# A change to a kernel

A Trainium2 kernel in raw Bass. Each change is traced through the code before it is run; then its result is given, and at the end why.

## The inputs

From the reference program:

~~~python
D_MODEL = 1024
BATCH = 1
SEQ = 2048
DEPTH = 1
DEC_BATCH = 8
DEC_SEQ = 4
PAST_LEN = 16384
PAGE_SIZE = 128
MIX_W = D_MODEL
MLSTM_W = MIX_W // 2
NH_M = 4
DV = MLSTM_W // NH_M
DK = DV // 2
CONV_CH = MIX_W - MLSTM_W
CONV_W = 3
D_FF = ((8 * D_MODEL + 3 * 256 - 1) // (3 * 256)) * 256
PLE_DIM = 256
CHUNK = 64
GATE_CAP = 15.0
EPS = 1e-6
PROJ_W = 2 * NH_M * DK + MLSTM_W + 2 * NH_M + MLSTM_W + 3 * CONV_CH
kernel_name = "hymba_mlstm_shortconv_decode_step"
_drawn_inputs = setup_inputs
def setup_inputs(seed: int = 0) -> dict:
    key = jax.random.key(seed)
    ks = jax.random.split(key, 24)
    nrm = jax.random.normal
    f32 = jnp.float32
    d = {}
    d["x_prompt"] = nrm(ks[0], (BATCH, SEQ, D_MODEL), f32)
    d["x_sample"] = nrm(ks[1], (DEC_BATCH, DEC_SEQ, D_MODEL), f32)
    d["p_prompt"] = nrm(ks[2], (DEPTH, BATCH, SEQ, PLE_DIM), f32)
    d["p_sample"] = nrm(ks[3], (DEPTH, DEC_BATCH, DEC_SEQ, PLE_DIM), f32)
    d["state_C"] = 0.5 * nrm(ks[4], (DEPTH, DEC_BATCH, NH_M, DK, DV), f32)
    d["state_n"] = 0.5 * nrm(ks[5], (DEPTH, DEC_BATCH, NH_M, DK), f32)
    d["state_m"] = 1.0 + 0.5 * nrm(ks[6], (DEPTH, DEC_BATCH, NH_M), f32)
    d["state_conv"] = nrm(ks[7], (DEPTH, DEC_BATCH, CONV_W - 1, CONV_CH), f32)
    d["g_mix"] = 1.0 + 0.02 * nrm(ks[8], (DEPTH, D_MODEL), f32)
    d["w_in"] = nrm(ks[9], (DEPTH, D_MODEL, PROJ_W), f32) * D_MODEL ** -0.5
    d["b_ig"] = 0.1 * nrm(ks[10], (DEPTH, NH_M), f32)
    d["b_fg"] = 3.0 + 0.1 * nrm(ks[11], (DEPTH, NH_M), f32)
    d["g_mh"] = 1.0 + 0.02 * nrm(ks[12], (DEPTH, MLSTM_W), f32)
    d["conv_w"] = nrm(ks[13], (DEPTH, CONV_W, CONV_CH), f32) * CONV_W ** -0.5
    d["w_out"] = nrm(ks[14], (DEPTH, MIX_W, D_MODEL), f32) * MIX_W ** -0.5
    d["g_ffn"] = 1.0 + 0.02 * nrm(ks[15], (DEPTH, D_MODEL), f32)
    d["w_gate"] = nrm(ks[16], (DEPTH, D_MODEL, D_FF), f32) * D_MODEL ** -0.5
    d["w_up"] = nrm(ks[17], (DEPTH, D_MODEL, D_FF), f32) * D_MODEL ** -0.5
    d["w_down"] = nrm(ks[18], (DEPTH, D_FF, D_MODEL), f32) * D_FF ** -0.5
    d["w_ple"] = nrm(ks[19], (DEPTH, PLE_DIM, D_MODEL), f32) * PLE_DIM ** -0.5
    d["g_ple"] = 1.0 + 0.02 * nrm(ks[20], (DEPTH, D_MODEL), f32)
    d["w_pg"] = nrm(ks[21], (DEPTH, D_MODEL, D_MODEL), f32) * D_MODEL ** -0.5
    d["g_final"] = 1.0 + 0.02 * nrm(ks[22], (D_MODEL,), f32)
    return d
def setup_inputs(seed=0):
    import zlib
    import numpy as np
    out = dict(_drawn_inputs(seed))
    spreads = {}
    factors = {'g_mh': 8.0, 'g_ffn': 5.001, 'g_ple': 7.965, 'g_final': 2.823}
    for name, (base, spread) in spreads.items():
        noise = np.random.default_rng([zlib.crc32(name.encode()), seed]).standard_normal(out[name].shape)
        drawn = base * np.exp(spread * noise) if base else spread * noise
        out[name] = __import__('jax').numpy.asarray(drawn.astype(out[name].dtype))
    for name, factor in factors.items():
        out[name] = (out[name] * factor).astype(out[name].dtype)
    return out
~~~

## The kernel

This version passes the check below. Parts that the changes do not touch are left out, as marked.

~~~python
from contextlib import ExitStack
import concourse.bass as bass
from concourse import mybir
ALU = mybir.AluOpType
ACT = mybir.ActivationFunctionType
F32 = mybir.dt.float32
F32R = mybir.dt.float32r
BF16 = mybir.dt.bfloat16
P = 128
D = 1024
KC = D // P
NH, DK, DV = 4, 64, 128
PAIRS = NH // 2
DFF = 2816
FFP = DFF // (2 * P)
# ... lines 16 to 18 left out
NB_S, NT_S = 8, 4
TS = NB_S * NT_S
SEQ = 2048
TW = 704
NW_ = TW // 2
# ... lines 24 to 31 left out
RING = 5
# ... lines 33 to 39 left out
PRODUCTS = ("P1", "P6", "P5", "P7", "P2", "P4", "P3")
FOUR_PRODUCTS = ("P1", "P7", "P5", "P6", "P2", "P4", "P3")
FIRST_PRODUCTS = ("P1", "P5", "P2", "P6", "P7", "P4", "P3")
WEIGHT_OF = {"P1": "A11", "P2": "A12", "P3": "S4", "P4": "A22", "P5": "S1", "P6": "S2", "P7": "S3"}
# ... lines 44 to 50 stand in the diff
class Super:
    def __init__(self, n):
        self.n = n
        self.sample = n == 2
        self.T = TW - TS if self.sample else TW
        self.N = self.T // 2
# ... lines 57 to 60 left out
        self.blocks = [slice(b * self.N, (b + 1) * self.N) for b in range(2)]
# ... lines 62 to 68 left out
                self.events[base + 8 * c + m] = (kind, c)
        self.chunks = [c for m, (kind, c) in sorted(self.events.items()) if kind == "scores"]
    def event(self, m, kind):
# ... lines 72 to 78 stand in the diff
        self.prepared, self.kept, self.loaded = prepared, kept, loaded
def build(nc, x_prompt, x_sample, p_prompt, p_sample, state_C, state_n, state_m, state_conv, g_mix, w_in,
          b_ig, b_fg, g_mh, conv_w, w_out, g_ffn, w_gate, w_up, w_down, w_ple, g_ple, w_pg, g_final,
# ... lines 82 to 84 left out
    stored_x = [nc.dram_tensor(f"stored_x{n}", (P, KC, TW), F32, kind="Internal").ap() for n in range(3)]
    SLOT = TW * 4
    origin = (nc.sbuf_base + 31) // 32 * 32
    def at(name, shape, dt, offset):
        return nc.alloc_sbuf_tensor_at(name, shape, dt, offset=offset)
# ... lines 90 to 93 left out
    qraw = at("qraw", [P, 7, 4, NW_], F32, origin + 30 * SLOT)
    R0 = origin + 44 * SLOT
    R = at("R", [P, KC, TW], F32, R0)
    hid = at("hid", [P, 2, 4, TW], F32R, R0)
    phi = at("phi", [P, 2, TW], F32R, R0)
    plo = at("plo", [P, 2, TW], F32R, R0 + 2 * SLOT)
    R23 = at("R23", [P, 4, NW_], F32, R0 + 2 * SLOT)
    R45 = at("R45", [P, 4, NW_], F32, R0 + 4 * SLOT)
    R67 = at("R67", [P, 4, NW_], F32, R0 + 6 * SLOT)
# ... lines 103 to 110 left out
    Rz = at("Rz", [P, 4, NW_], F32, z0)
# ... lines 112 to 119 left out
    mix0 = w0 + 20480 + RING * 4096
# ... lines 121 to 124 left out
    hn = at("hn", [P, NH, P], F32, mix0 + 7200)
    qz = at("qz", [P, NH, P], F32, mix0 + 9248)
    qwz = at("qwz", [P, NH, P], F32, mix0 + 11296)
    batch_t = at("batch_t", [P, NB_S, TS], F32, mix0 + 13344)
    pair_rows = at("pair_rows", [NH, PAIRS, P], F32, mix0 + 12288)
    xs = [at(f"xs{p}", [P, D], F32, mix0 + p * 4096) for p in range(2)]
    y_rows = [at(f"y_rows{p}", [P, D], F32, mix0 + p * 4096) for p in range(2)]
# ... lines 132 to 141 stand in the diff
    ess = at("ess", [P, TW], F32, mix0 + 11264)
    mixq = at("mixq", [P, 4, NW_], F32, mix0)
    mixr = at("mixr", [P, 4, NW_], F32, mix0 + 8448)
    cursor = [mix0 + 14848]
# ... lines 146 to 192 left out
        q.X, q.U = wide[q.n % 2], wide[1 - q.n % 2]
    def source(q, st, i):
# ... lines 195 to 201 left out
        if st == "out":
            if i == 5:
                return Rz[:, :, 0:q.N]
# ... lines 205 to 211 stand in the diff
    w_in_v, w_out_v, w_gate_v, w_up_v, w_down_v, w_ple_v, w_pg_v = (
        by_k(w[0]) for w in (w_in, w_out, w_gate, w_up, w_down, w_ple, w_pg))
    raws, entries, raw_end, raw_landed, sums_at = [], [], [], [], {}
# ... lines 215 to 259 left out
    def add_plain(src, ks, width, per):
        r, buf = add_raw([(slice(0, ks * width), src)])
        v = buf[:, 0:ks * width].rearrange("p (k n) -> p k n", k=ks)
        for j, (k, n) in enumerate(per):
            add_entry(r, v[:, k, n], 0, j == 0)
        raw_end.append(n_prepared[0])
    def banks_of(st, i):
# ... lines 267 to 270 left out
        if st == "up":
            return (3, 4, 5)
        if i == 0:
            return (0, 1, 2, 3, 4)
        return (0, 1, 2, 3) if FOUR else (3, 4, 5) if i % 2 else (0, 1, 2)
# ... lines 276 to 281 stand in the diff
            if i == 0:
                add_plain(w_in_v[:, :, COL_G:COL_G + P], 8, P, [(slice(0, 4), slice(0, P)), (slice(4, 8), slice(0, P))])
        for i in range(4):
            add_pair(q.n, w_out_v, 256 * i, product_order("out", i))
        add_plain(w_ple_v[:, :, :], 2, D, [(ALL2, slice(256 * n, 256 * n + 256)) for n in range(4)])
# ... lines 287 to 313 stand in the diff
        if st == "in" and q == 0:
            return None
        return operand_end[(q - (st == "in"), BEFORE[st], i)]
    with ExitStack() as ctx:
        bank = [ctx.enter_context(nc.psum_tensor(f"bank{b}", [P, 512], F32)) for b in range(8)]
        def sem(name):
            return ctx.enter_context(nc.semaphore(name))
        gmix_in, consts_in, consts_made = sem("gmix_in"), sem("consts_in"), sem("consts_made")
        landed = [sem("landed_even"), sem("landed_odd")]
        parts_kept, parts_loaded = [sem(f"parts_kept{j}") for j in range(4)], [sem(f"parts_loaded{j}") for j in range(4)]
# ... lines 324 to 330 stand in the diff
        x_sq, x_root, x_stored = sem("x_sq"), sem("x_root"), sem("x_stored")
        rows_g, lf_abs, lf_soft, softcap, rows_made, rows_exp, parts_clear, parts_made = (
            sem(n) for n in ("rows_g", "lf_abs", "lf_soft", "softcap", "rows_made", "rows_exp", "parts_clear", "parts_made"))
        v_ready, staged_q, staged_qw = sem("v_ready"), sem("staged_q"), sem("staged_qw")
        sq_done, root_in, root_done, sigmoided = sem("sq_done"), sem("root_in"), sem("root_done"), sem("sigmoided")
        z_made, conv_made, gated, merged = sem("z_made"), sem("conv_made"), sem("gated"), sem("merged")
        states_in, batch_queries, batch_keys, states_made = (
            sem("states_in"), sem("batch_queries"), sem("batch_keys"), sem("states_made"))
        p_in, reload0, reload1, p_hi, p_lo = sem("p_in"), sem("reload0"), sem("reload1"), sem("p_hi"), sem("p_lo")
        x_out, res_sq, res_sum, res_mean, res_root = (sem(n) for n in ("x_out", "res_sq", "res_sum", "res_mean", "res_root"))
        e_sq, e_sum, e_mean, e_root, e_done = (sem(n) for n in ("e_sq", "e_sum", "e_mean", "e_root", "e_done"))
        silu_done, h_raw, h_hi, h_lo, x3 = (sem(n) for n in ("silu_done", "h_raw", "h_hi", "h_lo", "x3"))
        sig_done, x4 = sem("sig_done"), sem("x4")
        gain_in, y_sq, y_root, y_made = sem("gain_in"), sem("y_sq"), sem("y_root"), sem("y_made")
        y_out = [sem(f"y_out{p}") for p in range(3)]
        small_out, cs_out = sem("small_out"), sem("cs_out")
        rows_in, rows_split, rows_joined = sem("rows_in"), sem("rows_split"), sem("rows_joined")
# ... lines 348 to 352 left out
        def last_read_of(q, i):
            return drained[(q, "in", i, "P2")], drained[(q, "in", i, "P3")]
        @block.tensor
        def _(pe):
            n_free, n_full, n_prod, n_entry = [0] * 8, [0] * 8, [0], [0]
            pe.wait_ge(consts_made, 1)
            def take(b):
                if n_free[b]:
                    pe.wait_ge(free[b], n_free[b])
                n_free[b] += 1
                return free[b], n_free[b]
            def filled(key, b, last):
                n_full[b] += 1
                last.then_inc(full[b], 1)
                written[key], drained[key] = (full[b], n_full[b]), (free[b], n_free[b])
            def multiplied(key, b, last):
                n_prod[0] += 1
                last.then_inc(prod, 1)
# ... lines 371 to 386 left out
            def pair(q, st, i, after, base):
# ... lines 388 to 395 left out
                for j, name in enumerate(order):
                    e, bk, op = n_entry[0], home[name], OPERAND_OF[name]
                    hi = whi[e % RING][:, :].rearrange("p (k n) -> p k n", k=4)
# ... lines 399 to 412 left out
            def gates(q):
# ... lines 414 to 416 left out
                hi = [whi[(e + n) % RING][:, :].rearrange("p (k n) -> p k n", k=4) for n in range(2)]
# ... lines 418 to 428 left out
            def plain(key, e, ks, n, bk, mh, ml):
                entry_ready(e)
                take(bk)
                width = 512 // ks
                hi = whi[e % RING][:, :].rearrange("p (k n) -> p k n", k=ks)
                lo = wlo[e % RING][:, :].rearrange("p (k n) -> p k n", k=ks)
                N = mh[0].shape[-1]
                for k in range(ks):
                    cols_ = slice(n * P, (n + 1) * P)
                    last = three(bank[bk][:, 0:N], hi[:, k, cols_], lo[:, k, cols_], mh[k], ml[k], k == 0, k == ks - 1)
                multiplied(key, bk, last)
                entry_end[e] = n_prod[0]
# ... lines 441 to 667 left out
            def ffn_after(q):
                def after(s):
# ... lines 670 to 672 left out
                    if s == 24:
                        pe.wait_ge(e_root, 2 * (q.n + 1))
                        for b in range(2):
# ... lines 676 to 698 stand in the diff
                        nxt = supers[q.n + 1]
                        if 5 <= s <= 15 and s % 2:
# ... lines 701 to 717 left out
            for q in supers:
# ... lines 719 to 725 left out
                for p in range(FFP):
                    pair(q, "gate", p, ffn_after(q), 14 * p)
# ... lines 728 to 735 stand in the diff
            q = supers[2]
            pe.wait_ge(x4, 8 * 3)
# ... lines 738 to 740 left out
        def _(sp):
# ... lines 742 to 808 left out
            def small_output(n):
                sp.wait_ge(*drained[("ST", 2, 4)])
                sp.wait_ge(rows_joined, 3)
                if n == 0:
                    dst, src = conv_sample[0].rearrange("b w c -> (b w) c"), s1[0:16, :, :].rearrange("r x c -> r (x c)")
                elif n == 1:
                    dst, src = conv_prompt[0, 0], s1[16:18, :, :].rearrange("r x c -> r (x c)")
                elif n == 2:
                    dst, src = n_sample[0].rearrange("b h d -> b (h d)"), s2[0:NB_S, 0:2, :].rearrange("b j d -> b (j d)")
                elif n == 3:
                    dst, src = n_prompt.rearrange("l b h d -> (l b) (h d)"), s2[0:1, 2:4, :].rearrange("b j d -> b (j d)")
                elif n == 4:
                    dst, src = C_prompt[0, 0].rearrange("(j hh) d e -> (hh d) j e", hh=2), state[:, :, 0:DV]
                elif n == 5:
                    dst, src = m_prompt[0, 0].rearrange("(h a) -> h a", a=1), carry[:, :]
                else:
                    dst, src = m_sample[0].rearrange("b h -> h b"), m_out[:, :]
# ... lines 826 to 879 left out
        def _(act):
# ... lines 881 to 886 left out
            def ahead():
                e = n_hi[0]
                n_hi[0] += 1
                if e >= len(entries):
                    return
                w = entries[e]
                if e >= RING:
                    act.wait_ge(prod, entry_end[e - RING])
                    before = entries[e - RING].kept
                    if before:
                        act.wait_ge(parts_kept[before % 4], 16 * ((before + 3) // 4))
                if w.loaded:
                    act.wait_ge(parts_kept[w.loaded % 4], 16 * ((w.loaded + 3) // 4))
                    act.dma_start(wring[e % RING][:, :].bitcast(F32), weight_parts[w.loaded - 1])\
                        .then_inc(parts_loaded[w.loaded % 4], 16)
                    return
                if w.first:
                    act.wait_ge(landed[w.raw % 2], raw_landed[w.raw])
                if w.total:
                    act.wait_ge(sums, w.total)
# ... lines 907 to 918 stand in the diff
            def pair(q, st, i, corner, after, base, func=ACT.Copy):
                n, a = PAIR_NO[(q.n, st, i)], banks_of(st, i)[0]
                for j, name in enumerate(product_order(st, i)):
                    ahead()
                    if name == "P1":
# ... lines 924 to 926 left out
                        nc.scalar.activation(t1[n % 2][:, 0:q.N], bank[a][:, 0:q.N], ACT.Copy).then_inc(free[a], 1)
                    if name == "P2" and corner is not None:
                        act.wait_ge(*written[(q.n, st, i, "P2")])
                        nc.scalar.activation(corner, bank[a][:, 0:q.N], func).then_inc(free[a], 1)
# ... lines 931 to 937 left out
            def x_evict(q, t, bk, m):
                t0, n = q.tiles[t]
                act.wait_ge(*written[("x", q.n, t, m)])
                nc.scalar.activation(R[:, 4 * m:4 * m + 4, t0:t0 + n], bank[bk][:, 0:4 * n].rearrange("p (c t) -> p c t", c=4),
                                     ACT.Copy).then_inc(free[bk], 1)
# ... lines 943 to 1061 left out
            def res_square(q, i):
# ... lines 1063 to 1066 left out
                nc.scalar.activation(sq[:, :, 0:q.T], q.X[:, 2 * i:2 * i + 2, 0:q.T], ACT.Square).then_inc(res_sq, 1)
            def p_high(q, g):
# ... lines 1069 to 1073 left out
                for m in range(2):
                    t0, n = q.tiles[2 * g + m]
                    src = bank[bk][:, 256 * m:256 * m + 256].rearrange("p (c n) -> p c n", c=2)[:, :, 0:n]
                    nc.scalar.activation(phi[:, :, t0:t0 + n], src, ACT.Copy).then_inc(p_hi, 1)
# ... lines 1078 to 1088 left out
            def embedding(q):
                for k in range(16):
# ... lines 1091 to 1096 left out
                    nc.scalar.activation(q.U[:, k // 2, q.blocks[k % 2]], bank[bk][:, 0:q.N], ACT.Copy).then_inc(free[bk], 1)
                    if k == 12:
                        high_of(q, "ffn", 0)
            def e_square(q, x):
                act.wait_ge(*drained[(q.n, "ple", 15)])
                if x:
                    act.wait_ge(e_sum, 8 * q.n + 2 * x)
                nc.scalar.activation(esq[:, :, 0:q.T], q.U[:, 2 * x:2 * x + 2, 0:q.T], ACT.Square).then_inc(e_sq, 1)
# ... lines 1105 to 1117 stand in the diff
                        high_of(q, "ffn", HIGHS["ffn"][2 + s])
# ... lines 1119 to 1125 stand in the diff
                        act.wait_ge(*drained[(q.n, "gate", p, "P4")])
                        nc.scalar.activation(sl[:, 1, 0:q.T], sl[:, 1, 0:q.T], ACT.Silu).then_inc(silu_done, 1)
                return after
            def up_after(q, p):
                def after(s):
                    if s == 0:
# ... lines 1132 to 1137 stand in the diff
            def pg_after(q, i):
                def after(j):
                    s = 7 * i + j
                    if i == 0 and j < 4:
                        high_of(q, "pg", HIGHS["pg"][3 + j])
# ... lines 1143 to 1146 left out
                    if j == 6:
                        act.wait_ge(*drained[(q.n, "pg", i, "P4")])
# ... lines 1149 to 1156 left out
                    if 6 <= s <= 16 and s % 2 == 0:
                        if s == 6:
                            act.wait_ge(low, LOW[(q.n, "pg", 3)])
# ... lines 1160 to 1167 left out
            def late_sigmoid(q, i):
                act.wait_ge(*drained[(q.n, "pg", i, "P3")])
                nc.scalar.activation(sg[:, 0, q.blocks[1]], sg[:, 0, q.blocks[1]], ACT.Sigmoid).then_inc(sig_done, 1)
# ... lines 1171 to 1181 left out
            for q in supers:
                for i in range(IN_PAIRS):
                    pair(q, "in", i, in_corner(q, i), in_after(q), 7 * i)
                    if i == 0:
                        ahead()
                        ahead()
                high_of(q, "out", 1)
                for i in range(4):
                    pair(q, "out", i, None, out_after(q), 7 * i)
                embedding(q)
                high_of(q, "ffn", 4)
# ... lines 1193 to 1212 stand in the diff
                if q.n < 2:
                    for i in (6, 3, 2):
                        high_of(supers[q.n + 1], "in", i)
# ... lines 1216 to 1219 left out
        def _(dve):
# ... lines 1221 to 1224 left out
            add, sub, mul = ALU.add, ALU.subtract, ALU.mult
# ... lines 1226 to 1231 left out
            def ahead():
                e = n_sum[0]
                n_sum[0] += 1
                for name, r, v, where, turn in sums_at.get(e, ()):
                    if name == "S1":
                        dve.wait_ge(landed[r % 2], raw_landed[r])
                        if "S1" in before:
                            dve.wait_ge(lo_done, entries[before["S1"]].prepared)
                            dve.wait_ge(sums, entries[before["S2"]].total)
                        nc.vector.tensor_tensor(s1[:, :, :], v["A21"], v["A22"], add).then_inc(sums, 1)
                    elif name == "S2":
                        if "S2" in before:
                            dve.wait_ge(lo_done, entries[before["S2"]].prepared)
                            dve.wait_ge(sums, entries[before["S4"]].total)
                        dve.wait_ge(sums, turn["S1"])
                        nc.vector.tensor_tensor(s2[:, :, :], s1[:, :, :], v["A11"], sub).then_inc(sums, 1)
                    elif name == "S3":
                        dve.wait_ge(sums, turn["S1"])
                        nc.vector.tensor_tensor(v["A21"], v["A11"], v["A21"], sub).then_inc(sums, 1)
                    else:
                        dve.wait_ge(lo_done, entries[where["A11"]].prepared)
                        dve.wait_ge(sums, max(turn["S2"], turn["S3"]))
                        nc.vector.tensor_tensor(v["A11"], v["A12"], s2[:, :, :], sub).then_inc(sums, 1)
                    before[name] = where[name]
            def low_of(q, st, i):
                dve.wait_ge(high, HIGH[(q.n, st, i)])
                nc.vector.tensor_tensor(qlo[:, i, :, 0:q.N], source(q, st, i), qhi[:, i, :, 0:q.N], sub).then_inc(low, 1)
# ... lines 1259 to 1332 left out
            def x_evict(q, t, bk):
                t0, n = q.tiles[t]
                dve.wait_ge(*written[("x", q.n, t, 1)])
                nc.vector.tensor_copy(R[:, 4:8, t0:t0 + n], bank[bk][:, 0:4 * n].rearrange("p (c t) -> p c t", c=4))\
                    .then_inc(free[bk], 1)
            def x_normed(q, half, b):
                blk, bk = q.blocks[b], 6 + b
# ... lines 1340 to 1345 left out
            def in_part(q, part):
                N, c = q.N, q.blocks
                if part == "B11":
                    x_normed(q, 0, 0).then_inc(src_ready, 1)
                if part == "T1":
                    link(x_normed(q, 0, 1))
                    made(q, "in", 0)
                    nc.vector.tensor_tensor(R[:, 0:4, c[1]], R[:, 0:4, c[1]], R[:, 0:4, c[0]], sub).then_inc(src_ready, 1)
                if part == "B22":
                    x_normed(q, 1, 1).then_inc(src_ready, 1)
                    made(q, "in", 2)
                    dve.sem_inc(free[7], 1)
                if part == "B21":
                    x_normed(q, 1, 0).then_inc(src_ready, 1)
                    made(q, "in", 1)
                    dve.sem_inc(free[6], 1)
                if part == "T2":
                    made(q, "in", 4, 2)
                    nc.vector.tensor_tensor(mixq[:, :, 0:N], R[:, 4:8, c[1]], R[:, 0:4, c[1]], sub).then_inc(src_ready, 1)
                if part == "T3":
                    free_operand(q, "in", 6)
                    made(q, "in", 5)
                    nc.vector.tensor_tensor(qraw[:, 6, :, 0:N], mixq[:, :, 0:N], R[:, 0:4, c[0]], sub).then_inc(src_ready, 1)
                if part == "T4":
                    free_operand(q, "in", 3)
                    made(q, "in", 5)
                    nc.vector.tensor_tensor(qraw[:, 3, :, 0:N], R[:, 4:8, c[0]], mixq[:, :, 0:N], sub).then_inc(src_ready, 1)
            def t_sums(q, st, which):
                c = q.blocks
                if st == "out":
                    b11, t1_, b21, b22, t2_ = q.U[:, 0:4, c[0]], q.U[:, 0:4, c[1]], q.U[:, 4:8, c[0]], q.U[:, 4:8, c[1]], Rz
# ... lines 1377 to 1383 stand in the diff
                    nc.vector.tensor_tensor(t2_, b22, t1_, sub).then_inc(src_ready, 1)
                if which == 6:
# ... lines 1386 to 1392 stand in the diff
            def y_gained(q, t, banks, dst):
                n, no = q.tiles[t][1], y_tile_no(q.n, t)
                dve.wait_ge(y_root, no + 1)
                for m, bk in enumerate(banks):
                    nc.vector.scalar_tensor_tensor(dst[0:n, m * 512:(m + 1) * 512], bank[bk][0:n, :], y_roots[0:n, no % 3:no % 3 + 1],
                                                   gain_row[0:n, m * 512:(m + 1) * 512], mul, mul).then_inc(free[bk], 1)
            def gate_bias(q):
                for b in range(2):
                    dve.wait_ge(*written[(q.n, "gates", b)])
                    nc.vector.tensor_scalar(G[0:2 * NH, q.blocks[b]], bank[6 + b][0:2 * NH, 0:q.N], bias8[:, 0:1], None, add)\
                        .then_inc(free[6 + b], 1)
# ... lines 1404 to 1406 left out
            def row_masks(q):
                dve.wait_ge(low2, LOW2[(q.n, "in")])
# ... lines 1409 to 1414 left out
            def gate_logs(q):
                T = q.T
                dve.wait_ge(lf_soft, q.n + 1)
                for b in range(2):
                    nc.vector.scalar_tensor_tensor(LF[0:NH, q.blocks[b]], bank[5 + 2 * b][0:NH, 0:q.N], 0.0, EM[0:NH, q.blocks[b]],
                                                   ALU.min, sub).then_inc(free[5 + 2 * b], 1)
# ... lines 1421 to 1676 left out
            def f_normed(q, half, b, dst):
                blk = q.blocks[b]
# ... lines 1679 to 1684 left out
            def embedding(q):
# ... lines 1686 to 1690 left out
                f_normed(q, 0, 0, R45).then_inc(src_ready, 1)
                link(f_normed(q, 0, 1, mixq))
                made(q, "ffn", 0)
                nc.vector.tensor_tensor(mixq[:, :, 0:q.N], mixq[:, :, 0:q.N], R45[:, :, 0:q.N], sub).then_inc(src_ready, 1)
                low_of(q, "ffn", 0)
                f_normed(q, 1, 0, mixr).then_inc(src_ready, 1)
                made(q, "ffn", 1)
                dve.sem_inc(free[3], 1)
                low_of(q, "ffn", 4)
                free_operand(q, "ffn", 2)
                f_normed(q, 1, 1, qraw[:, 2]).then_inc(src_ready, 1)
                made(q, "ffn", 2)
                dve.sem_inc(free[4], 1)
                t_sums(q, "ffn", 5)
            def e_add(q, x):
                dve.wait_ge(e_sq, 4 * q.n + x + 1)
                for c in range(2):
                    if x == 0 and c == 0:
                        nc.vector.tensor_copy(ess[:, 0:q.T], esq[:, 0, 0:q.T]).then_inc(e_sum, 1)
                    else:
                        dve.wait_ge(e_sum, 8 * q.n + 2 * x + c)
                        nc.vector.tensor_tensor(ess[:, 0:q.T], ess[:, 0:q.T], esq[:, c, 0:q.T], add).then_inc(e_sum, 1)
            def e_normed(q, b, cs):
# ... lines 1714 to 1716 left out
                for c in cs:
                    u = q.U[:, c, q.blocks[b]]
                    nc.vector.scalar_tensor_tensor(u, u, gple[:, c:c + 1], bank[bk][:, 0:q.N], mul, mul).then_inc(e_done, 1)
# ... lines 1720 to 1731 stand in the diff
                        low_of(q, "ffn", (1, 5, 6, 3)[s])
                        if s < 2:
                            t_sums(q, "ffn", (6, 3)[s])
                    if s == 0 and p:
                        hidden_low(q, p - 1, 0)
# ... lines 1737 to 1741 left out
            def up_after(q, p):
                def after(s):
                    if p == 0 and s in (3, 5):
                        e_add(q, (s - 3) // 2)
                    if p == 1 and s == 1:
# ... lines 1747 to 1752 stand in the diff
            def up_corner(q, p):
                def corner(c, b):
                    if (c, b) == (1, 1):
                        dve.wait_ge(silu_done, 2 * FFP * q.n + 2 * p + 1)
                    if (c, b) == (0, 0):
                        dve.wait_ge(*drained[(q.n, "gate", p, "P2")])
# ... lines 1759 to 1789 stand in the diff
                dve.wait_ge(sig_done, no)
                if c == 0:
                    dve.wait_ge(*drained[(q.n, "pg", i, "P2")])
                if i == 0 and c:
                    dve.wait_ge(e_done, 16 * (q.n + 1))
                link(nc.vector.tensor_tensor(g, g, q.U[:, 2 * i + c, 0:q.T], mul))
                x = q.X[:, 2 * i + c, 0:q.T]
                nc.vector.tensor_tensor(x, x, g, add).then_inc(x4, 1)
# ... lines 1798 to 1837 left out
            for q in supers:
# ... lines 1839 to 1848 left out
                low_of(q, "out", 1)
                t_sums(q, "out", 6)
                for i in range(4):
                    pair(q, "out", i, lambda c, b: q.X[:, 2 * i + c, q.blocks[b]], add, out_corner(q, i), out_after(q), 7 * i, x_out)
                embedding(q)
# ... lines 1854 to 1867 stand in the diff
                gated_add(q, 3, 1)
                gated_add(q, 3, 0)
# ... lines 1870 to 1881 left out
        def _(pool):
# ... lines 1883 to 1903 left out
            def ahead():
                e = n_lo[0]
                n_lo[0] += 1
                if e >= len(entries):
                    return
                w = entries[e]
                if not w.prepared:
                    return
                n_low[0] = w.prepared
                pool.wait_ge(hi_done, w.prepared)
                k = w.src.shape[1]
                v = "p (k n) -> p k n"
                nc.gpsimd.tensor_tensor(wlo[e % RING][:, :].rearrange(v, k=k), w.src, whi[e % RING][:, :].rearrange(v, k=k),
                                        ALU.subtract).then_inc(lo_done, 1)
            def low_of(q, st):
                pool.wait_ge(high, HIGH[(q.n, st, 2)])
                if st == "ffn":
                    pool.wait_ge(src_ready, SOURCE[(q.n, "ffn", 5)])
                nc.gpsimd.tensor_tensor(qlo[:, 2, :, 0:q.N], source(q, st, 2), qhi[:, 2, :, 0:q.N], ALU.subtract).then_inc(low2, 1)
# ... lines 1923 to 2000 left out
            def in_after(q):
                def after(s):
                    if s == 2:
                        low_of(q, "in")
                    if s == 4:
                        pool.wait_ge(low, LOW[(q.n, "in", 3)])
                        pool.wait_ge(low2, LOW2[(q.n, "in")])
# ... lines 2008 to 2027 left out
            def pair(after, base):
                for j in range(7):
                    ahead()
# ... lines 2031 to 2043 stand in the diff
                        roots_of_x(supers[q.n + 1])
                return after
            for e in range(AHEAD):
                ahead()
            roots_of_x(supers[0])
            for q in supers:
# ... lines 2050 to 2056 left out
                for k in range(4):
                    ahead()
                    if k == 1:
                        inverse_means(q, res_mean, res_root)
# ... lines 2061 to 2067 stand in the diff
                        ahead()
                        inverse_means(q, e_mean, e_root)
                        for k in range(5):
# ... lines 2071 to 2077 stand in the diff
            q = supers[2]
            for t in range(NTILE):
                root_of_y(q, t)
INS = ["x_prompt", "x_sample", "p_prompt", "p_sample", "state_C", "state_n", "state_m", "state_conv", "g_mix", "w_in",
       "b_ig", "b_fg", "g_mh", "conv_w", "w_out", "g_ffn", "w_gate", "w_up", "w_down", "w_ple", "g_ple", "w_pg", "g_final"]
OUTS = [("y_prompt", (1, SEQ, D)), ("y_sample", (NB_S, NT_S, D)), ("C_prompt", (1, 1, NH, DK, DV)),
# ... lines 2084 to 2101 left out
~~~

## The check

Each version is built for the chip and then run in the instruction-level simulator with its race detector on. The run must end, and the outputs must be finite and agree with the reference within bounds. A version can fail by a data race, a semaphore race, a deadlock, NaN or inf, wrong values, a read of memory that it has not written, or a refusal by the build. The simulator fills memory that was never written with NaN and refuses most reads of bytes that still belong to an earlier tile. The race detector takes semaphore waits and drains, with what follows from them, as order. Queue order serves between TensorE's matmuls and transposes, except in the row-tile case below; on another engine it does not order a compute instruction's write after an earlier compute instruction's read, whatever the distance. It also counts as data races, when nothing orders them, two engines on one PSUM bank and 32-partition quadrant, reads included; two matmuls from different row tiles of one tiling mode into one bank and quadrant; and two Pool instructions in which different Q7 cores both read or both write the same 16 partitions, the cores being counted from each operand's start partition. A wait on an engine's compute instruction covers its earlier compute instructions. Most reads of SBUF or PSUM bytes last written under another tensor's name are refused, padding included.

## Change 1, to the kernel above

~~~diff
--- before.py
+++ after.py
@@ -44,7 +44,7 @@
 OPERAND_OF = {"P1": 0, "P2": 1, "P3": 2, "P4": 3, "P5": 4, "P6": 5, "P7": 6}
 SOURCES = {"in": (0, 4, 1, 2, 5, 6, 3), "out": (0, 4, 5, 6, 3), "ffn": (0, 4, 1, 2, 5, 6, 3), "pg": (4, 5, 6, 3)}
 HIGHS = {"in": (0, 4, 1, 5, 6, 3, 2), "out": (0, 4, 1, 5, 6, 3, 2), "ffn": (0, 4, 1, 5, 6, 3, 2),
-         "pg": (0, 1, 4, 5, 6, 3, 2)}
+         "pg": (0, 4, 1, 5, 6, 3, 2)}
 STAGES = ("in", "out", "ffn", "pg")
 def counted(keys):
     return {k: i + 1 for i, k in enumerate(keys)}
@@ -72,7 +72,9 @@
         got = self.events.get(m)
         return got[1] if got and got[0] == kind else None
 def down_before(p):
-    return p // 2 - 1 if p % 2 == 0 and 2 <= p < FFP - 1 else None
+    return p // 2 if p % 2 and p < FFP - 1 else None
+def on_pool(q, st, i):
+    return q > 0 and st != "in" and i == 3
 class Entry:
     def __init__(self, raw, src, total, first, prepared, kept, loaded):
         self.raw, self.src, self.total, self.first = raw, src, total, first
@@ -132,10 +134,9 @@
     gain_row = at("gain_row", [P, D], F32, mix0 + 8192)
     junk = at("junk", [P, 512], BF16, mix0 + 13824)
     sg = at("sg", [P, 2, TW], F32, mix0 + 8192)
+    diff = at("diff", [P, 4, NW_], F32, mix0 + 8192)
     sl = at("sl", [P, 2, TW], F32, mix0)
     sq = at("sq", [P, 2, TW], F32, mix0)
-    hid10_lo = at("hid10_lo", [P, 2, TW], F32R, mix0)
-    hid10_hi = at("hid10_hi", [P, 2, TW], F32R, mix0 + 5632)
     ss = at("ss", [P, TW], F32, mix0 + 5632)
     pst = at("pst", [P, NTILE, PLE], F32, mix0 + 8448)
     esq = at("esq", [P, 2, TW], F32, mix0 + 5632)
@@ -205,7 +206,7 @@
             return {0: q.U[:, 0:4, c[0]], 4: q.U[:, 0:4, c[1]], 1: q.U[:, 4:8, c[0]], 2: q.U[:, 4:8, c[1]]}[i]
         if st == "ffn":
             return {0: R45, 4: mixq, 1: mixr, 2: qraw[:, 2], 5: R67}[i][:, :, 0:q.N]
-        return {0: q.X[:, 0:4, c[0]], 1: q.X[:, 4:8, c[0]], 2: q.X[:, 4:8, c[1]], 4: R67[:, :, 0:q.N],
+        return {0: q.X[:, 0:4, c[0]], 1: q.X[:, 4:8, c[0]], 2: q.X[:, 4:8, c[1]], 4: diff[:, :, 0:q.N],
                 5: R23[:, :, 0:q.N]}[i]
     def by_k(w):
         return w.rearrange("(k p) n -> p k n", p=P)
@@ -276,6 +277,13 @@
     def product_order(st, i):
         return {5: FIRST_PRODUCTS, 4: FOUR_PRODUCTS, 3: PRODUCTS}[len(banks_of(st, i))]
     ALL4, ALL2 = slice(0, 4), slice(0, 2)
+    def add_down(g):
+        if g == 0:
+            add_plain(w_down_v[:, 0:2, :], 2, D, [(ALL2, slice(256 * n, 256 * n + 256)) for n in range(4)])
+            return
+        for a in range(2):
+            add_plain(w_down_v[:, 4 * g - 2:4 * g + 2, 512 * a:512 * a + 512], 4, 512,
+                      [(ALL4, slice(P * n, P * n + P)) for n in range(4)])
     for q in supers:
         for i in range(IN_PAIRS):
             add_pair(q.n, w_in_v, IN_COLS[i], product_order("in", i))
@@ -287,27 +295,26 @@
         for p in range(FFP):
             add_pair(q.n, w_gate_v, 256 * p, product_order("gate", p))
             if down_before(p) is not None:
-                for a in range(2):
-                    add_plain(w_down_v[:, 4 * down_before(p):4 * down_before(p) + 4, 512 * a:512 * a + 512], 4, 512,
-                              [(ALL4, slice(P * n, P * n + P)) for n in range(4)])
+                add_down(down_before(p))
             add_pair(q.n, w_up_v, 256 * p, product_order("up", p))
-        for a in range(2):
-            add_plain(w_down_v[:, 16:20, 512 * a:512 * a + 512], 4, 512, [(ALL4, slice(P * n, P * n + P)) for n in range(4)])
-        add_plain(w_down_v[:, 20:22, :], 2, D, [(ALL2, slice(256 * n, 256 * n + 256)) for n in range(4)])
+        add_down(5)
         for i in range(4):
             add_pair(q.n, w_pg_v, 256 * i, product_order("pg", i))
     RAWS = len(raws) // 3
     entry_end = [0] * len(entries)
     written, drained = {}, {}
     operand_end = {}
-    SOURCE = counted((q, st, i) for q in range(3) for st in STAGES for i in SOURCES[st])
+    SOURCE = counted((q, st, i) for q in range(3) for st in STAGES for i in SOURCES[st] if not on_pool(q, st, i))
     HIGH = counted((q, st, i) for q in range(3) for st in STAGES for i in HIGHS[st])
     LOW = counted((q, st, i) for q in range(3) for st in STAGES for i in HIGHS[st] if i != 2)
+    FOURTH = counted((q, st) for q in (1, 2) for st in ("out", "ffn", "pg"))
     LOW2 = counted((q, st) for q in range(3) for st in STAGES)
     STAGED = counted((q.n, c) for q in supers for c in q.chunks)
     SEQUENCE = [(st, i) for st, n in (("in", IN_PAIRS), ("out", 4)) for i in range(n)]
     SEQUENCE += [(w, p) for p in range(FFP) for w in ("gate", "up")] + [("pg", i) for i in range(4)]
     PAIR_NO = {(q, st, i): n + len(SEQUENCE) * q for q in range(3) for n, (st, i) in enumerate(SEQUENCE)}
+    HIDDEN = counted((q, p, c, b) for q in range(3) for p in range(FFP)
+                     for c, b in (((1, None), (0, None)) if p < FFP - 1 else ((0, 0), (1, None), (0, 1))))
     PAIR_KEYS = [(q, st, i) for q in range(3) for st, i in SEQUENCE]
     BEFORE = {"in": "pg", "out": "in", "ffn": "out", "pg": "ffn"}
     def freed(q, st, i):
@@ -324,7 +331,7 @@
         sums, hi_done, lo_done, prod = sem("sums"), sem("hi_done"), sem("lo_done"), sem("prod")
         full = [sem(f"full{b}") for b in range(8)]
         free = [sem(f"free{b}") for b in range(8)]
-        src_ready, high, low, low2 = sem("src_ready"), sem("high"), sem("low"), sem("low2")
+        src_ready, high, low, low2, fourth = sem("src_ready"), sem("high"), sem("low"), sem("low2"), sem("fourth")
         dve_own, pool_own, act_own = sem("dve_own"), sem("pool_own"), sem("act_own")
         x_in = [sem("x_in0"), sem("x_in1")]
         xin_in = [sem(f"xin_in{t}") for t in range(NTILE)]
@@ -676,23 +683,20 @@
                             spread(("e", q.n, b), q, b, 7 - b, mean_roots)
                 return after
             def down(q, g):
-                e = n_entry[0]
-                pe.wait_ge(h_hi, 2 * FFP * q.n + 4 * g + 4)
-                pe.wait_ge(h_lo, 2 * FFP * q.n + 4 * g + 4)
+                e, ks = n_entry[0], 4 if g else 2
+                xs_ = range(4) if g else (2, 3)
                 for k in range(16):
                     b = q.blocks[k % 2]
-                    plain((q.n, "down", g, k), e + k // 2, 4, 0, 6 + k % 2, [hid[:, 0, c, b] for c in range(4)],
-                          [hid[:, 1, c, b] for c in range(4)])
-                n_entry[0] += 8
-            def down_last(q):
-                e = n_entry[0]
-                pe.wait_ge(h_hi, 2 * FFP * (q.n + 1))
-                pe.wait_ge(h_lo, 2 * FFP * (q.n + 1))
-                for k in range(16):
-                    o, b = k % 8, q.blocks[k // 8]
-                    plain((q.n, "down", 5, k), e + o // 2, 2, o % 2, 6 + k % 2, [hid10_hi[:, c, b] for c in range(2)],
-                          [hid10_lo[:, c, b] for c in range(2)])
-                n_entry[0] += 4
+                    if g == 5:
+                        need = (q.n, FFP - 1, 0, 1) if k % 2 else (q.n, FFP - 1, 1, None)
+                    else:
+                        need = (q.n, 2 * g, 0, None)
+                    if k < 2:
+                        pe.wait_ge(h_hi, HIDDEN[need])
+                        pe.wait_ge(h_lo, HIDDEN[need])
+                    plain((q.n, "down", g, k), e + (k // 2 if g else k // 4), ks, 0 if g else k // 2 % 2, 6 + k % 2,
+                          [hid[:, 0, c, b] for c in xs_], [hid[:, 1, c, b] for c in xs_])
+                n_entry[0] += 8 if g else 4
             def pg_after(q):
                 def after(s):
                     if q.n < 2:
@@ -728,8 +732,7 @@
                     if down_before(p) is not None:
                         down(q, down_before(p))
                     pair(q, "up", p, ffn_after(q), 14 * p + 7)
-                down(q, 4)
-                down_last(q)
+                down(q, 5)
                 for i in range(4):
                     pair(q, "pg", i, pg_after(q), 7 * i)
             assert n_entry[0] == len(entries)
@@ -907,12 +910,14 @@
                 k = w.src.shape[1]
                 nc.scalar.activation(whi[e % RING][:, :].rearrange("p (k n) -> p k n", k=k), w.src, ACT.Copy).then_inc(hi_done, 1)
             def high_of(q, st, i):
-                if i in SOURCES[st]:
+                if on_pool(q.n, st, i):
+                    act.wait_ge(fourth, FOURTH[(q.n, st)])
+                elif i in SOURCES[st]:
                     act.wait_ge(src_ready, SOURCE[(q.n, st, i)])
                 elif st == "out":
                     act.wait_ge(gated, 6 * q.n + (5 if i == 1 else 6))
                 else:
-                    act.wait_ge(x3, 16 * q.n + (4, 8, 16)[i])
+                    act.wait_ge(x3, 16 * q.n + (7, 15, 16)[i])
                 if freed(q.n, st, i):
                     act.wait_ge(prod, freed(q.n, st, i))
                 nc.scalar.activation(qhi[:, i, :, 0:q.N], source(q, st, i), ACT.Copy).then_inc(high, 1)
@@ -1105,13 +1110,16 @@
             def late_silu(q, p):
                 act.wait_ge(*drained[(q.n, "gate", p, "P3")])
                 nc.scalar.activation(sl[:, 0, q.blocks[1]], sl[:, 0, q.blocks[1]], ACT.Silu).then_inc(silu_done, 1)
-            def hidden_high(q, p, c):
-                g, x = p // 2, 2 * (p % 2) + c
-                act.wait_ge(h_raw, 3 * FFP * q.n + 3 * p + (2 if c else 3))
-                if 0 < g and p < FFP - 1:
+            def hidden_high(q, p, c, b=None):
+                g, x = (p + 1) // 2, 2 * ((p + 1) % 2) + c
+                blk = slice(0, q.T) if b is None else q.blocks[b]
+                if b == 0:
+                    act.wait_ge(*drained[(q.n, "up", p, "P2")])
+                else:
+                    act.wait_ge(h_raw, 3 * FFP * q.n + 3 * p + (2 if c else 3))
+                if g:
                     act.wait_ge(*written[(q.n, "down", g - 1, 15)])
-                dst = hid10_hi[:, c, 0:q.T] if p == FFP - 1 else hid[:, 0, x, 0:q.T]
-                nc.scalar.activation(dst, sl[:, c, 0:q.T], ACT.Copy).then_inc(h_hi, 1)
+                nc.scalar.activation(hid[:, 0, x, blk], sl[:, c, blk], ACT.Copy).then_inc(h_hi, 1)
             def gate_after(q, p):
                 def after(s):
                     if p == 0 and s < 5:
@@ -1119,7 +1127,7 @@
                     if s == 0 and p:
                         hidden_high(q, p - 1, 0)
                     if s == 3 and p:
-                        act.wait_ge(h_lo, 2 * FFP * q.n + 2 * p)
+                        act.wait_ge(h_lo, HIDDEN[(q.n, p - 1, 0, None)])
                     if p == 1 and s in (1, 4):
                         e_square(q, 2 + (s - 1) // 3)
                     if s == 6:
@@ -1132,6 +1140,8 @@
                         late_silu(q, p)
                     if p == 0 and s in (2, 4):
                         e_square(q, (s - 2) // 2)
+                    if p == FFP - 1 and s == 5:
+                        hidden_high(q, p, 0, 0)
                     if s == 6:
                         hidden_high(q, p, 1)
                 return after
@@ -1193,20 +1203,17 @@
                 for p in range(FFP):
                     pair(q, "gate", p, sl[:, 0, q.blocks[0]], gate_after(q, p), 0, ACT.Silu)
                     if down_before(p) is not None:
-                        for e in range(8):
+                        for e in range(8 if down_before(p) else 4):
                             ahead()
                     pair(q, "up", p, None, up_after(q, p), 0)
-                ahead()
-                hidden_high(q, FFP - 1, 0)
-                for e in range(7):
+                hidden_high(q, FFP - 1, 0, 1)
+                for e in range(8):
                     ahead()
-                ahead()
-                high_of(q, "pg", 0)
+                    if e == 4:
+                        high_of(q, "pg", 0)
+                    if e == 5:
+                        high_of(q, "pg", 4)
                 high_of(q, "pg", 1)
-                ahead()
-                ahead()
-                high_of(q, "pg", 4)
-                ahead()
                 for i in range(4):
                     pair(q, "pg", i, sg[:, 0, q.blocks[0]], pg_after(q, i), 0, ACT.Sigmoid)
                 late_sigmoid(q, 3)
@@ -1377,7 +1384,7 @@
                 elif st == "ffn":
                     b11, t1_, b21, b22, t2_ = R45[:, :, 0:q.N], mixq[:, :, 0:q.N], mixr[:, :, 0:q.N], qraw[:, 2, :, 0:q.N], R67
                 else:
-                    b11, t1_, b21, b22, t2_ = q.X[:, 0:4, c[0]], R67[:, :, 0:q.N], q.X[:, 4:8, c[0]], q.X[:, 4:8, c[1]], R23
+                    b11, t1_, b21, b22, t2_ = q.X[:, 0:4, c[0]], diff[:, :, 0:q.N], q.X[:, 4:8, c[0]], q.X[:, 4:8, c[1]], R23
                 t2_ = t2_[:, :, 0:q.N]
                 if which == 5:
                     made(q, st, 4)
@@ -1386,7 +1393,7 @@
                     free_operand(q, st, 6)
                     made(q, st, 5)
                     nc.vector.tensor_tensor(qraw[:, 6, :, 0:q.N], t2_, b11, sub).then_inc(src_ready, 1)
-                if which == 3:
+                if which == 3 and not on_pool(q.n, st, 3):
                     free_operand(q, st, 3)
                     made(q, st, 5)
                     nc.vector.tensor_tensor(qraw[:, 3, :, 0:q.N], b21, t2_, sub).then_inc(src_ready, 1)
@@ -1720,12 +1727,11 @@
                 if cs[-1] == 7:
                     dve.wait_ge(e_done, 16 * q.n + 8 * b + 8)
                     dve.sem_inc(free[bk], 1)
-            def hidden_low(q, p, c):
-                x = 2 * (p % 2) + c
-                dve.wait_ge(h_hi, 2 * FFP * q.n + 2 * p + (1 if c else 2))
-                hi = hid10_hi[:, c, 0:q.T] if p == FFP - 1 else hid[:, 0, x, 0:q.T]
-                dst = hid10_lo[:, c, 0:q.T] if p == FFP - 1 else hid[:, 1, x, 0:q.T]
-                nc.vector.tensor_tensor(dst, sl[:, c, 0:q.T], hi, sub).then_inc(h_lo, 1)
+            def hidden_low(q, p, c, b=None):
+                x = 2 * ((p + 1) % 2) + c
+                blk = slice(0, q.T) if b is None else q.blocks[b]
+                dve.wait_ge(h_hi, HIDDEN[(q.n, p, c, b)])
+                nc.vector.tensor_tensor(hid[:, 1, x, blk], sl[:, c, blk], hid[:, 0, x, blk], sub).then_inc(h_lo, 1)
             def gate_after(q, p):
                 def after(s):
                     if p == 0 and s < 4:
@@ -1747,6 +1753,8 @@
                         mean_squares(q, "e", 6, e_mean, 2 * (q.n + 1))
                     if p == 1 and s == 6:
                         e_normed(q, 0, (0, 1))
+                    if p == FFP - 1 and s == 5:
+                        hidden_low(q, p, 0, 0)
                     if s == 6:
                         hidden_low(q, p, 1)
                 return after
@@ -1759,31 +1767,27 @@
                     if (c, b) == (0, 1):
                         dve.wait_ge(silu_done, 2 * FFP * q.n + 2 * p + 2)
                 return corner
-            def down(q, g, ks):
-                for k in ks:
-                    if k % 2 == 0:
-                        ahead()
-                    c, blk, bk = k // 2, q.blocks[k % 2], 6 + k % 2
-                    dve.wait_ge(*written[(q.n, "down", g, k)])
-                    x = q.X[:, c, blk]
-                    nc.vector.tensor_tensor(x, x, bank[bk][:, 0:q.N], add).then_inc(free[bk], 1)
-            def down_last(q):
+            def down(q, g):
                 c = q.blocks
                 for k in range(16):
-                    if k in (0, 2, 4, 6):
+                    if k % (2 if g else 4) == 0:
                         ahead()
-                    o, blk, bk = k % 8, c[k // 8], 6 + k % 2
-                    dve.wait_ge(*written[(q.n, "down", 5, k)])
+                    o, blk, bk = k // 2, c[k % 2], 6 + k % 2
+                    dve.wait_ge(*written[(q.n, "down", g, k)])
                     x = q.X[:, o, blk]
-                    nc.vector.tensor_tensor(x, x, bank[bk][:, 0:q.N], add).then_inc(x3, 1)
+                    last = nc.vector.tensor_tensor(x, x, bank[bk][:, 0:q.N], add)
+                    if g < 5:
+                        last.then_inc(free[bk], 1)
+                        continue
+                    last.then_inc(x3, 1)
                     dve.wait_ge(x3, 16 * q.n + k + 1)
                     dve.sem_inc(free[bk], 1)
                     if k == 7:
+                        nc.vector.tensor_tensor(diff[:, :, 0:q.N], q.X[:, 0:4, c[1]], q.X[:, 0:4, c[0]], sub).then_inc(src_ready, 1)
+                    if k == 9:
                         low_of(q, "pg", 0)
-                    if k == 11:
-                        nc.vector.tensor_tensor(R67[:, :, 0:q.N], q.X[:, 0:4, c[1]], q.X[:, 0:4, c[0]], sub).then_inc(src_ready, 1)
-                    if k == 13:
-                        low_of(q, "pg", 1)
+                    if k == 12:
+                        low_of(q, "pg", 4)
             def gated_add(q, i, c):
                 no = 8 * q.n + 2 * i + (1 if c else 2)
                 g = sg[:, c, 0:q.T]
@@ -1854,14 +1858,12 @@
                 for p in range(FFP):
                     pair(q, "gate", p, lambda c, b: sl[:, c, q.blocks[b]], None, free_now, gate_after(q, p), 0)
                     if down_before(p) is not None:
-                        down(q, down_before(p), range(16))
+                        down(q, down_before(p))
                     pair(q, "up", p, lambda c, b: sl[:, c, q.blocks[b]], mul, up_corner(q, p), up_after(q, p), 0, h_raw)
-                down(q, 4, range(0, 1))
-                hidden_low(q, FFP - 1, 0)
-                down(q, 4, range(1, 16))
-                down_last(q)
+                hidden_low(q, FFP - 1, 0, 1)
+                down(q, 5)
                 t_sums(q, "pg", 5)
-                low_of(q, "pg", 4)
+                low_of(q, "pg", 1)
                 t_sums(q, "pg", 6)
                 for i in range(4):
                     pair(q, "pg", i, lambda c, b: sg[:, c, q.blocks[b]], None, free_now, pg_after(q, i), 0)
@@ -2031,13 +2033,24 @@
                     after(base + j)
             def nothing(s):
                 return None
+            def fourth_sum(q, st):
+                c, N = q.blocks, q.N
+                b21, t2 = {"out": (q.U[:, 4:8, c[0]], Rz), "ffn": (mixr[:, :, 0:N], R67), "pg": (q.X[:, 4:8, c[0]], R23)}[st]
+                if freed(q.n, st, 3):
+                    pool.wait_ge(prod, freed(q.n, st, 3))
+                pool.wait_ge(src_ready, SOURCE[(q.n, st, 5)])
+                nc.gpsimd.tensor_tensor(qraw[:, 3, :, 0:N], b21, t2[:, :, 0:N], ALU.subtract).then_inc(fourth, 1)
             def last_operand(q, st):
                 def after(j):
+                    if j == 1 and on_pool(q.n, st, 3):
+                        fourth_sum(q, st)
                     if j == (4 if st == "ffn" else 3):
                         low_of(q, st)
                 return after
             def pg_after(q):
                 def after(s):
+                    if s == 1 and on_pool(q.n, "pg", 3):
+                        fourth_sum(q, "pg")
                     if s == 3:
                         low_of(q, "pg")
                     if q.n < 2 and s == 16:
@@ -2061,7 +2074,7 @@
                 for p in range(FFP):
                     pair(last_operand(q, "ffn") if p == 0 else nothing, 0)
                     if down_before(p) is not None:
-                        for k in range(8):
+                        for k in range(8 if down_before(p) else 4):
                             ahead()
                     if p == 1:
                         ahead()
@@ -2071,7 +2084,7 @@
                             ahead()
                     else:
                         pair(nothing, 0)
-                for k in range(12):
+                for k in range(8):
                     ahead()
                 for i in range(4):
                     pair(pg_after(q), 7 * i)
~~~

### Trace

1. The diff in order.
- `HIGHS["pg"]` becomes 0,4,1,5,6,3,2.
- `down_before` moves the down groups to odd p; `on_pool` is new.
- `diff` replaces R67 as the pg T1, at mix0+8192; hid10_lo and hid10_hi go.
- `add_down` regroups the w_down entries. SOURCE loses operand 3 for q>0 outside "in"; FOURTH, HIDDEN and semaphore `fourth` are added.
- PE `down` covers all groups, on banks 6 and 7.
- ACT: `high_of` thresholds 7,15,16; `hidden_high` by block; the tail is reordered.
- DVE: `hidden_low`, `down`, `t_sums`. Pool: `fourth_sum` and the ahead counts.

2. Weights. Rows for g=0 are chunks 0:2, and for g=1..5 they are 4g-2..4g+1, so g=5 takes 18..21. Hidden p supplies chunks 2p and 2p+1. The new x = 2*((p+1)%2)+c puts p=0 at 2,3, p=9 at 0,1 and p=10 at 2,3. PE uses `(2, 3)` for g=0 and 0..3 otherwise, so g=5 meets p=9 then p=10. For g=0, k=5 gives entry e+1, column 0, output chunk 2, which is columns 256:384: correct.

3. Entry counts. Old: 4*8+8+4 = 44; new: 4+5*8 = 44. Raws are 11 in both. ACT and Pool call ahead 4 times for g=0 and 8 otherwise. DVE calls it when k%4==0 (4 times) or k%2==0 (8). The tail is 8 everywhere. The counts agree.

4. Can a hidden tile be overwritten under a running down group? down(g) stands before up p=2g+1. Hidden p=1 has g=1 and waits for `written[(q.n, "down", 0, 15)]`, and PE issues that group before up 1. p=9 and p=10 wait for group 4, issued before up 9. DVE writes the low half after h_hi, which carries the same wait. No overwrite.

5. HIDDEN values. For q=0: p=0 is 1,2; p=9 is 19,20; p=10 is 21 (c=0,b=0), 22 (c=1), 23 (c=0,b=1). ACT emits the first at s==5, the second at s==6 and the third after the pair; DVE matches. PE k=0 of group 5 reads block 0 and waits for 22; k=1 reads block 1 and waits for 23. `HIDDEN[(q.n, p - 1, 0, None)]` uses p-1 at most 9, so the key exists.

6. Is sl[:,0,block 0] finished at s==5? up has three banks, so PRODUCTS puts P2 at j=4. ACT waits for `drained[(q.n, "up", p, "P2")]`. The DVE pair body is left out; h_raw counts three corners per pair, which leaves the (0,0) product to the bank's free increment. The printed lines agree with that reading.

7. Do p=0's new hidden slots collide with live tiles? The high half goes to slots 2,3 and the low half to 6,7, over R67. R67 is read by high_of 5, low_of 5, t_sums 6 and the fourth sum. ACT waits for `fourth` (q>0) or src_ready (q=0) in high_of 3, DVE waits for high 3 in low_of 3, and low_of 5 is consumed by P6 before the gate corners drain. hidden_low comes later, in up 0. Closed. R23's bytes held plo, whose ple readers e_square has already waited for.

8. `fourth_sum` on Pool. It reads mixr, U or X with R67, Rz or R23, all SBUF F32 on 128 partitions, which GpSimd may touch. It writes qraw[:,3] after `prod` reaches freed(...), so the last product of the earlier stage, which needed that operand's low and high, is over. Its source wait is SOURCE 5; DVE completed mixr before that, and in "out" the same wait follows b22, gated later than b21. FOURTH runs 1..6 in Pool's order out, ffn, pg.

9. Does a later writer overtake Pool's read? mixr spans mix0+8448..14080. esq (5632..11264) is written by ACT in up 0, after ACT waited for `fourth` in gate 0. ess (11264..14080) is written by DVE after e_sq, hence after that too. X and R23 in pg: DVE's gated_add follows low_of 3, which waits for high 3; ACT's evicts follow its own wait. Ordered.

10. `diff` occupies mix0+8192 + 4*352*4 = 13824, exactly sg's bytes. It is written at k==7, after the x3 wait for 8, so chunks 0..3 of both blocks are final. Readers: high_of 4, low_of 4 and t_sums 5. Could sg land first? pg pair 0 has five banks, order P1,P5,P2. P2 needs low of operand 1, and DVE issues low_of 1 after t_sums 5. The ACT corner waits for P2 written, so every diff read is complete, and no reader meets sg's name. The earlier tenants ess and mixr ended many products before, through the e roots.

11. x3 thresholds: output chunk is k//2, block k%2. Source 0 needs k=6 (7), source 1 needs k=14 (15), source 2 needs k=15 (16). HIGH order 0,4,1 is issued at e==4, e==5 and after the loop, then 5,6,3,2. DVE lows follow 0 (k==9), 4 (k==12), 1. PE's order P1,P5,P2 rises with it.

12. Does the tail deadlock? ACT blocks at e==4 on x3 7. PE reaches k=6 with entry 3 of the group, long prepared, and DVE frees banks without needing high until k==9. At k==12 DVE waits for high 4; ACT's sixth ahead needs at most the entry used up to k=11, which DVE has freed banks for. high_of 1 waits for k=14, after DVE passes k==12. No ring closes.

13. Group 0 now sits before up 1, near the e statistics on banks 6 and 7. The root spreading at s==24 comes after it on PE, and DVE's mean_squares at up 1, s==1 also follows. If the square sums were issued on PE before s==21, down 0 would wait for a bank that DVE frees only after down 0. That PE line is left out; DVE's place corresponds to s==22. e_normed ends in left-out lines; group 1 is now later, at p=3.

14. R23 is written by t_sums 5 over hid slots 2,3. DVE has waited for group 5's k=15 written, so all PE reads are over. X is accumulated across groups with each bank's free chain covering the previous group's same column.

15. Forecast: no fault follows from the printed lines. The riskiest new access is `diff` under sg, closed by low_of 1 standing after t_sums 5. The remaining doubt is bank 6 at p=1, which rests on an omitted line. A pass is expected.

Verdict before the run: it passes the check (chance of passing: 79 in 100).

### Result

The version passed the check. It also gave the right result on a Trainium2 chip.

## Why change 1 passed

A near version failed with a data race:

~~~text
RaceCondition: Single-core race (core 0)
WRITE(R67_66) without proper synchronization with prior op READ(hid_61) which is PE instruction #4641, but this WRITE is only synchronized with PE instructions through #4633.
Prior Instruction I-5720 :  PE Matmult out=[dt.float32@bank6_set:[[512, 128], [1, 352]]] in=[dt.float32r@hid_61_set+4224:[[5632, 128], [1, 352]], dt.float32r@wring2_80_set+256:[[1024, 128], [1, 128]]] start_tensor_calc=False stop_tensor_calc=False tile_size=(128, 128) tile_position=(0, 0) 
[cut]
~~~

From that version to this one:

~~~diff
--- before.py
+++ after.py
@@ -45,5 +45,5 @@
 SOURCES = {"in": (0, 4, 1, 2, 5, 6, 3), "out": (0, 4, 5, 6, 3), "ffn": (0, 4, 1, 2, 5, 6, 3), "pg": (4, 5, 6, 3)}
 HIGHS = {"in": (0, 4, 1, 5, 6, 3, 2), "out": (0, 4, 1, 5, 6, 3, 2), "ffn": (0, 4, 1, 5, 6, 3, 2),
-         "pg": (0, 1, 4, 5, 6, 3, 2)}
+         "pg": (0, 4, 1, 5, 6, 3, 2)}
 STAGES = ("in", "out", "ffn", "pg")
 def counted(keys):
@@ -135,4 +135,5 @@
     junk = at("junk", [P, 512], BF16, mix0 + 13824)
     sg = at("sg", [P, 2, TW], F32, mix0 + 8192)
+    diff = at("diff", [P, 4, NW_], F32, mix0 + 8192)
     sl = at("sl", [P, 2, TW], F32, mix0)
     sq = at("sq", [P, 2, TW], F32, mix0)
@@ -206,5 +207,5 @@
         if st == "ffn":
             return {0: R45, 4: mixq, 1: mixr, 2: qraw[:, 2], 5: R67}[i][:, :, 0:q.N]
-        return {0: q.X[:, 0:4, c[0]], 1: q.X[:, 4:8, c[0]], 2: q.X[:, 4:8, c[1]], 4: R67[:, :, 0:q.N],
+        return {0: q.X[:, 0:4, c[0]], 1: q.X[:, 4:8, c[0]], 2: q.X[:, 4:8, c[1]], 4: diff[:, :, 0:q.N],
                 5: R23[:, :, 0:q.N]}[i]
     def by_k(w):
@@ -1384,5 +1385,5 @@
                     b11, t1_, b21, b22, t2_ = R45[:, :, 0:q.N], mixq[:, :, 0:q.N], mixr[:, :, 0:q.N], qraw[:, 2, :, 0:q.N], R67
                 else:
-                    b11, t1_, b21, b22, t2_ = q.X[:, 0:4, c[0]], R67[:, :, 0:q.N], q.X[:, 4:8, c[0]], q.X[:, 4:8, c[1]], R23
+                    b11, t1_, b21, b22, t2_ = q.X[:, 0:4, c[0]], diff[:, :, 0:q.N], q.X[:, 4:8, c[0]], q.X[:, 4:8, c[1]], R23
                 t2_ = t2_[:, :, 0:q.N]
                 if which == 5:
@@ -1783,5 +1784,5 @@
                     dve.sem_inc(free[bk], 1)
                     if k == 7:
-                        nc.vector.tensor_tensor(R67[:, :, 0:q.N], q.X[:, 0:4, c[1]], q.X[:, 0:4, c[0]], sub).then_inc(src_ready, 1)
+                        nc.vector.tensor_tensor(diff[:, :, 0:q.N], q.X[:, 0:4, c[1]], q.X[:, 0:4, c[0]], sub).then_inc(src_ready, 1)
                     if k == 9:
                         low_of(q, "pg", 0)
~~~

The easiest place to break is the first pg difference, which DVE now writes at `k == 7` of group 5. Eight of that group's sixteen outputs are still to come, and each reads its own block of all four hidden slots, high and low, `hid[:, 1, c, b]` with slots 2 and 3 included.

In the near version this write went to `R67`, at `R0 + 6 * SLOT`. The message's `hid_61_set+4224` is 6*704 elements: low half, slot 2, block 0, which is where `R67` begins. DVE had waited only through PE #4633, its `written` wait for k=7. The read #4641, on bank6, belongs to a later output, likely k=8. The deciding rule comes from the message and the stated check: a write over another engine's read needs a wait that covers that read.

Here `diff = at("diff", [P, 4, NW_], F32, mix0 + 8192)` covers mix0+8192 to mix0+13824, clear of `hid` and of `sl`, which ends at mix0+5632. Its later tenant `sg` is held back because P2 of pg pair 0 needs `low_of(q, "pg", 1)`, issued after `t_sums(q, "pg", 5)`. R23 also lies over `hid`, but is written only after k=15.

The new `HIGHS["pg"]` order matches ACT's 0, 4, 1. With the old order, `low_of(q, "pg", 4)` at `k == 12` would wait for the third high, which needs x3 15 while DVE stands at 13: a deadlock by the printed lines. The near version still had the old order, but its run reported the race, so no run shows this deadlock.

The trace in hindsight. The forecast was right. Step 10 decided it: `diff` equals `sg`'s bytes, is written after x3 8, and is fully read before `sg` lands. One remark in step 13 is false: group 1 is not later now. The old `down_before` put it at p=4 and the new one at p=3, so it moved one pair earlier, as group 0 did from p=2 to p=1; the pass shows that this did no harm here. No other step is contradicted by the printed lines. The trace never says why R67 would not do at `k == 7`; step 14 makes the matching argument only for R23, after k=15. Step 11 lists the order 0, 4, 1 without saying what the old order would do. Step 13 rested on an omitted PE line, step 6 on the omitted DVE pair body, step 12 on the unprinted `AHEAD`, and step 9 partly on omitted pg lines. The pass settles for the simulated run the bank 6 doubt and the tail's progress; the separate chip run gave the right result.

To carry over. When a scratch write moves earlier into a matmul group, check whether its bytes alias an operand that the group's remaining outputs still read, and recount any ordered semaphore whose producers were reordered with it.
